# A change to a kernel

A Trainium2 kernel in Tile. Each change is traced through the code before it is run; then its result is given, and at the end why.

## The inputs

From the reference program:

~~~python
D_MODEL = 2048
BATCH = 1
SEQ = 256
DEPTH = 1
N_HEADS = 16
QK_NOPE_DIM = 128
ROPE_DIM = 64
V_HEAD_DIM = 128
Q_LORA_RANK = 512
KV_LORA_RANK = 512
MLA_WIDTH = N_HEADS * V_HEAD_DIM
CONV_WIDTH = D_MODEL
CONV_K = 3
ROPE_THETA = 10000.0
RMS_EPS = 1e-6
BLOCK_Q = 128
IN_SPLIT = [
    Q_LORA_RANK,
    KV_LORA_RANK,
    ROPE_DIM,
    MLA_WIDTH,
    CONV_WIDTH,
    CONV_WIDTH,
    CONV_WIDTH,
    CONV_WIDTH,
    D_MODEL,
    D_MODEL,
]
IN_TOTAL = sum(IN_SPLIT)
kernel_name = "hybrid_mla_shortconv_gated_merge"
_drawn_inputs = setup_inputs
def setup_inputs(seed: int = 0) -> dict:
    key = jax.random.key(seed)
    ks = jax.random.split(key, 16)
    f32 = jnp.float32
    def w(k, shape, fan_in):
        return jax.random.normal(k, shape, f32) * (fan_in ** -0.5)
    def gain(k, n):
        return 1.0 + 0.02 * jax.random.normal(k, (n,), f32)
    x = jax.random.normal(ks[0], (BATCH, SEQ, D_MODEL), f32)
    start = jax.random.randint(ks[1], (BATCH, 1), 0, 1024, dtype=jnp.int32)
    positions = start + jnp.arange(SEQ, dtype=jnp.int32)[None, :]
    return {
        "x": x,
        "positions": positions,
        "pre_norm_g": gain(ks[2], D_MODEL),
        "w_in": w(ks[3], (D_MODEL, IN_TOTAL), D_MODEL),
        "q_a_norm_g": gain(ks[4], Q_LORA_RANK),
        "w_q_b": w(ks[5], (Q_LORA_RANK, N_HEADS * (QK_NOPE_DIM + ROPE_DIM)), Q_LORA_RANK),
        "kv_a_norm_g": gain(ks[6], KV_LORA_RANK),
        "w_kv_b": w(ks[7], (KV_LORA_RANK, N_HEADS * (QK_NOPE_DIM + V_HEAD_DIM)), KV_LORA_RANK),
        "conv_w": w(ks[8], (CONV_K, CONV_WIDTH), CONV_K),
        "w_o_mla": w(ks[9], (MLA_WIDTH, D_MODEL), MLA_WIDTH),
        "w_o_conv": w(ks[10], (CONV_WIDTH, D_MODEL), CONV_WIDTH),
        "w_out": w(ks[11], (D_MODEL, D_MODEL), D_MODEL),
        "post_norm_g": gain(ks[12], D_MODEL),
    }
def setup_inputs(seed=0):
    import zlib
    import numpy as np
    out = dict(_drawn_inputs(seed))
    spreads = {}
    factors = {'q_a_norm_g': 8.0, 'kv_a_norm_g': 8.0, 'post_norm_g': 4.103}
    for name, (base, spread) in spreads.items():
        noise = np.random.default_rng([zlib.crc32(name.encode()), seed]).standard_normal(out[name].shape)
        drawn = base * np.exp(spread * noise) if base else spread * noise
        out[name] = __import__('jax').numpy.asarray(drawn.astype(out[name].dtype))
    for name, factor in factors.items():
        out[name] = (out[name] * factor).astype(out[name].dtype)
    return out
~~~

## The kernel

This version passes the check below.

~~~python
import math
from contextlib import ExitStack
import numpy as np
import concourse.bass as bass
import concourse.tile as tile
from concourse import mybir
from concourse._compat import with_exitstack
from concourse.masks import make_causal_mask, make_identity
F32 = mybir.dt.float32
F32R = mybir.dt.float32r
I32 = mybir.dt.int32
AF = mybir.ActivationFunctionType
ALU = mybir.AluOpType
PSUM = bass.MemoryType.PSUM
P = 128
S = 256
NT = S // P
D = 2048
KD = D // P
H = 16
DN = 128
DR = 64
DV = 128
R = 512
KR = R // P
HG = 2
NG = H // HG
EPS = 1e-6
SCALE = 1.0 / math.sqrt(DN + DR)
MASKED = -3e38
UNIT = 2048
LINE = 32
HALF = UNIT // 2
SQ = S // 4
XW = S + R
PV = {}
_at = 0
for _name, _n in (
    ("pre_g", KD), ("q_g", KR), ("kv_g", KR),
    ("cw0", KD), ("cw1", KD), ("cw2", KD), ("freq", 1), ("sign", 1),
):
    PV[_name] = (_at, _n)
    _at += _n
PV_N = _at
def _two_pi():
    from fractions import Fraction
    return Fraction("6.28318530717958647692528676655900576839433879875021164195")
def _parts_exact(bits, n):
    from fractions import Fraction
    x = _two_pi()
    out = []
    for _ in range(n):
        e = math.frexp(float(x))[1]
        q = Fraction(2) ** (e - bits)
        c = (x / q).__floor__() * q
        out.append(float(c))
        x -= c
    return out
FINE = _parts_exact(9, 7)
COARSE = _parts_exact(16, 3)
_terms = [(2.0**29 * c, 0, c) for c in FINE] + [(2.0**14 * c, 1, c) for c in FINE]
TERMS = [(w, c) for m, w, c in sorted(_terms, reverse=True) if m > 2.0**-29]
@with_exitstack
def tile_layer(ctx: ExitStack, tc: tile.TileContext, xw, x, pos, pvec, post_g, wc, wi, wkr, wqk, wrv, wsq, out):
    nc = tc.nc
    def matmul(*a, **kw):
        return tc.keep_in_program_order(nc.tensor.matmul(*a, **kw))
    def transpose(*a):
        return tc.keep_in_program_order(nc.tensor.transpose(*a))
    const = ctx.enter_context(tc.tile_pool(name="const", bufs=1))
    top = ctx.enter_context(tc.tile_pool(name="top", bufs=1, side="right"))
    ssq = top.tile([P, NT, LINE // 2], F32, name="ssq")
    part = top.tile([P, LINE], F32, name="part")[:, :NT]
    row_s = [top.tile([P, LINE], F32, name=f"fss{t}")[:, :1] for t in range(NT)]
    row_r = [top.tile([P, LINE], F32, name=f"frr{t}")[:, :1] for t in range(NT)]
    top.tile([P, 120], F32, name="top_pad")
    wpool = ctx.enter_context(tc.tile_pool(name="wpool", bufs=1))
    psum = ctx.enter_context(tc.tile_pool(name="psum", bufs=1, space=PSUM))
    plan = []
    def add(ap, width=UNIT):
        plan.append((ap, width))
        return len(plan) - 1
    n_wi = 0
    def add_wi():
        nonlocal n_wi
        n_wi += 1
        return add(wi[n_wi - 1])
    u_qa = [add(xw[i], 2 * XW) for i in range(KD // 2)]
    u_ckv = [add(wc[k]) for k in range(4)]
    u_kr = add(wkr, HALF)
    u_head, u_grp = [[0] * 5 for _ in range(H)], [[0, 0] for _ in range(NG)]
    order = []
    for h in range(H):
        g, second = divmod(h, HG)
        if h == 0:
            order += [(h, 0), (h, 1), (0, "a"), (0, "b"), (h, 2), (h, 3), (h, 4), (1, "a")]
        else:
            order += [(h, i) for i in range(5)]
            if g + 1 < NG:
                order.insert(-1, (g + 1, "ab"[second]))
    for i, j in order:
        if j == "a":
            u_grp[i][0] = add(wqk[i])
        elif j == "b":
            u_grp[i][1] = add(wrv[i], 3 * HALF // 2)
        else:
            u_head[i][j] = add_wi()
    u_d = [[[add(wsq[n, c, k]) for k in range(4)] for n in range(4)] for c in range(4)]
    u_out = [[add(wsq[4, c, k]) for k in range(4)] for c in range(4)]
    raws, splits, early = {}, {}, {}
    done = {"raw": 0, "split": 0}
    def load_raw(i):
        ap, w = plan[i]
        t = early.get(i)
        if t is None:
            t = wpool.tile([P, UNIT], F32, name=f"raw{i}", tag="raw", bufs=3)
        cuts = {0: (S, XW, 2 * XW), 1: (0, XW, 2 * XW), 2: (0, XW, 2 * XW)}.get(i, (0, w))
        for a, b in zip(cuts[:-1], cuts[1:]):
            nc.sync.dma_start(out=t[:, a:b], in_=ap[:, a:b])
        raws[i] = t
        if i == u_ckv[1]:
            tc.keep_in_program_order(nc.sync.dma_start(out=x_tok, in_=x))
    def split_unit(i):
        t, w = raws.pop(i), plan[i][1]
        parts = []
        if i == u_kr:
            t = t[:, :w].rearrange("p (k c) -> p k c", k=KD)
            for h in range(2):
                both = wpool.tile([P, HALF], F32R, name=f"whi{i}_{h}", tag="whi", bufs=5)
                both = both[:, :].rearrange("p (k j c) -> p k j c", k=KD // 2, j=2)
                ks = slice(h * KD // 2, (h + 1) * KD // 2)
                split_act(both[:, :, 0], both[:, :, 1], t[:, ks])
                parts.append(both.rearrange("p k j c -> p k (j c)"))
            splits[i] = parts
            return
        if i <= u_qa[-1]:
            hi, lo = (wpool.tile([P, HALF], F32R, name=f"{o}{i}", tag=o, bufs=5) for o in ("whi", "wlo"))
            for j in range(2):
                k, o = 2 * i + j, j * XW
                src = x_first if k == 0 else t[:, o : o + S]
                split_scaled(x_both, src, k)
                split_act(hi[:, j * R : (j + 1) * R], lo[:, j * R : (j + 1) * R], t[:, o + S : o + XW], True)
            splits[i] = [(hi, lo)]
            return
        for h in range(0, w, HALF):
            n = min(HALF, w - h)
            if u_out[3][0] <= i < u_out[3][3]:
                hi, lo = (op.tile([P, HALF], F32R, name=f"w{o}{i}_{h}") for o in ("hi", "lo"))
            else:
                hi = wpool.tile([P, HALF], F32R, name=f"whi{i}_{h}", tag="whi", bufs=5)
                lo = wpool.tile([P, HALF], F32R, name=f"wlo{i}_{h}", tag="wlo", bufs=5)
            split_act(hi[:, :n], lo[:, :n], t[:, h : h + n])
            parts.append((hi, lo))
        splits[i] = parts
    def ahead(i, raw=3, split=1):
        while done["raw"] < min(i + raw, len(plan)):
            load_raw(done["raw"])
            done["raw"] += 1
        while done["split"] < min(i + 1 + split, len(plan)):
            while done["raw"] <= done["split"]:
                load_raw(done["raw"])
                done["raw"] += 1
            split_unit(done["split"])
            done["split"] += 1
    def take(i):
        ahead(i)
        parts = splits.pop(i)
        def piece(j, n):
            o = j * n
            h, o = o // HALF, o % HALF
            return parts[h][0][:, o : o + n], parts[h][1][:, o : o + n]
        return piece
    def bank(name, tag="mm", bufs=4):
        return psum.tile([P, 512], F32, name=name, tag=tag, bufs=bufs)
    def product(ps, a, b, first, last):
        (ah, al), (bh, bl) = a, b
        matmul(ps, ah, bh, start=first, stop=False)
        matmul(ps, ah, bl, start=False, stop=False)
        matmul(ps, al, bh, start=False, stop=last)
    def halves(blocks):
        for ps, w, both, first, _ in blocks:
            matmul(ps[:, :], w[0], both, start=first, stop=False)
        for ps, w, both, _, last in blocks:
            matmul(ps[:, :S], w[1], both[:, :S], start=False, stop=last)
    def split_act(hi, lo, src, keep=False):
        a = nc.scalar.activation(hi, src, AF.Copy)
        b = nc.vector.tensor_tensor(lo, src, hi.bitcast(F32), op=ALU.subtract)
        if keep:
            tc.keep_in_program_order(a)
            tc.keep_in_program_order(b)
    pv = const.tile([P, -(-PV_N // LINE) * LINE + S], F32, name="pv")
    nc.scalar.dma_start(out=pv[:, :], in_=pvec)
    x_first = pv[:, -(-PV_N // LINE) * LINE :]
    def col(name, k=0):
        o, _ = PV[name]
        return pv[:, o + k : o + k + 1]
    ident = const.tile([P, P], F32, name="ident")
    make_identity(nc, ident[:, :])
    ones = const.tile([P, P], F32, name="ones")
    nc.gpsimd.memset(ones[:, :], 1.0)
    mhalf = const.tile([P, 1], F32, name="mhalf")
    nc.gpsimd.memset(mhalf[:, :], -0.5)
    hpi = const.tile([P, 1], F32, name="hpi")
    nc.gpsimd.memset(hpi[:, :], math.pi / 2)
    warm = const.tile([P, 1], F32, name="warm")
    nc.scalar.activation(warm[:, :], mhalf[:, :], AF.Sigmoid)
    idle = bank("idle", tag="sm", bufs=1)
    for _ in range(9):
        matmul(idle[:, :P], ones[:, :], ones[:, :], start=True, stop=True)
    const.tile([P, LINE - 8 + 112], F32, name="const_pad")
    cos_t = const.tile([P, S], F32, name="cos_t")
    sin_t = const.tile([P, S], F32, name="sin_t")
    r_x = const.tile([P, S], F32, name="r_x")
    r_both = const.tile([P, LINE], F32, name="r_both")
    r_col, r_sq = r_both[:, :NT], r_both[:, NT : 2 * NT]
    main = ctx.enter_context(ExitStack())
    hp = main.enter_context(tc.tile_pool(name="hp", bufs=1))
    x_both = hp.tile([P, KD, 2 * S], F32R, name="x_both")
    fstack = main.enter_context(ExitStack())
    fp = fstack.enter_context(tc.tile_pool(name="fp", bufs=1, side="right"))
    at_f = fp.tile([P, H, S], F32, name="at_f")
    cv_f = fp.tile([P, KD, S], F32, name="cv_f")
    bstack = main.enter_context(ExitStack())
    bp = bstack.enter_context(tc.tile_pool(name="bp", bufs=1, side="right"))
    qa = bp.tile([P, KR, 2 * S], F32R, name="qa")
    ckv = bp.tile([P, KR, 2 * S], F32R, name="ckv")
    kr = bp.tile([P, 2, S], F32R, name="kr")
    bp.tile([P, 4 * LINE], F32, name="bp_pad")
    mask = bp.tile([P, 3 * P], F32, name="mask")
    nc.gpsimd.memset(mask[:, :], 0.0)
    for o in (0, 2 * P):
        make_causal_mask(nc, mask[:, o : o + P], mask_val=MASKED)
    lat_f = {n: at_f[:, 4 * i : 4 * i + 4, :].rearrange("p (t k) s -> p t (k s)", t=NT) for i, n in enumerate(("qa", "ckv"))}
    kr_f, kr_g = at_f[:, 8, :], at_f[:, 9, :]
    x_tok = cv_f[:, :, :].rearrange("p (t k) s -> p t (k s)", t=NT)
    n = 2 * XW // S
    for i, area in enumerate((cv_f[:, :n, :], cv_f[:, n : 2 * n, :], at_f[:, H - n :, :])):
        early[u_qa[3 + i]] = area.rearrange("p k s -> p (k s)")
    def temp(name, shape=(P, S), dt=F32, bufs=2, tag=None):
        tag, n = tag or name.rstrip("0123456789_"), shape[-1]
        if n % LINE == 0:
            return bp.tile(list(shape), dt, name=name, tag=tag, bufs=bufs)
        return bp.tile([P, -(-n // LINE) * LINE], dt, name=name, tag=tag, bufs=bufs)[:, :n]
    def split_scaled(dst, src, k):
        if k == 0:
            a = nc.vector.tensor_scalar(dst[:, k, :S], src, col("pre_g", k), None, op0=ALU.mult)
        else:
            a = nc.scalar.activation(dst[:, k, :S], src, AF.Copy, scale=col("pre_g", k))
        tc.keep_in_program_order(a)
        tc.keep_in_program_order(
            nc.vector.scalar_tensor_tensor(
                dst[:, k, S:], src, col("pre_g", k), dst[:, k, :S].bitcast(F32), op0=ALU.mult, op1=ALU.subtract
            )
        )
    def squares(name, chunks):
        ss = temp(f"ss_{name}", (P, NT), tag="rms_s")
        for t, (src, junk) in enumerate(chunks):
            a = nc.scalar.activation(junk, src, AF.Square, accum_out=ss[:, t : t + 1])
            if name == "x":
                tc.keep_in_program_order(a)
        return ss
    def inverse_root(r, v):
        tc.keep_in_program_order(
            nc.gpsimd.tensor_tensor(r, v, mhalf[:, :].to_broadcast([P, NT]), op=ALU.pow)
        )
    def input_norm():
        ss = squares("x", [(x_tok[:, t, :], x_tok[:, t, :]) for t in range(NT)])
        v = temp("v_x", (P, NT), tag="rms_v")
        nc.vector.tensor_scalar(v[:, :], ss[:, :], 1.0 / D, EPS, op0=ALU.mult, op1=ALU.add)
        inverse_root(r_col[:, :], v[:, :])
        nc.vector.tensor_tensor(r_sq[:, :], r_col[:, :], r_col[:, :], op=ALU.mult)
        dgs = []
        for t in range(NT):
            dg = temp(f"dg{t}", (P, P), tag=f"rms_d{t}", bufs=1)
            nc.vector.tensor_scalar(dg[:, :], ident[:, :], r_col[:, t : t + 1], None, op0=ALU.mult)
            dgs.append(dg)
        return dgs
    def input_rows(dgs):
        rb = bank("rb", tag="sm", bufs=1)
        for t in range(NT):
            matmul(rb[:, t * P : (t + 1) * P], ones[:, :], dgs[t][:, :], start=True, stop=True)
        nc.scalar.activation(r_x[:, :], rb[:, :S], AF.Copy)
    def whole(dst, ps):
        t = temp("half")
        nc.scalar.activation(t[:, :], ps[:, S:], AF.Copy)
        nc.vector.tensor_tensor(dst, ps[:, :S], t[:, :], op=ALU.add)
    def rows(dst):
        nc.vector.tensor_tensor(dst, dst, r_x[:, :], op=ALU.mult)
    def project(u, name, both=x_both, **kw):
        w = take(u)
        ps = bank(name, **kw)
        halves([(ps, w(k, P), both[:, k, :], k == 0, k == KD - 1) for k in range(KD)])
        return ps
    def tables():
        pi = temp("ta_i", (P, SQ), I32, 1)
        for q in range(4):
            nc.gpsimd.dma_start(
                out=pi[32 * q : 32 * q + 32, :], in_=pos[:, SQ * q : SQ * (q + 1)].to_broadcast([32, SQ])
            )
        y, n1, n2, r = (temp(f"ta_{n}", (P, SQ), bufs=1) for n in "ymnr")
        def scale(*a, **kw):
            tc.keep_in_program_order(nc.gpsimd.tensor_scalar(*a, **kw))
        def minus(*a):
            tc.keep_in_program_order(nc.gpsimd.tensor_tensor(*a, op=ALU.subtract))
        tc.keep_in_program_order(nc.gpsimd.tensor_copy(y[:, :], pi[:, :]))
        scale(r[:, :], y[:, :], col("freq"), None, op0=ALU.mult)
        def less(r, n, c):
            scale(y[:, :], n[:, :], c, None, op0=ALU.mult)
            minus(r[:, :], r[:, :], y[:, :])
        inv = 1.0 / (2.0 * math.pi)
        big, small = 1.5 * 2.0**38, 1.5 * 2.0**23
        scale(y[:, :], r[:, :], inv, None, op0=ALU.mult)
        scale(n1[:, :], y[:, :], big, big, op0=ALU.add, op1=ALU.subtract)
        minus(n2[:, :], y[:, :], n1[:, :])
        scale(n2[:, :], n2[:, :], small, small, op0=ALU.add, op1=ALU.subtract)
        for w, c in TERMS:
            less(r, (n1, n2)[w], c)
        scale(n1[:, :], r[:, :], inv, small, op0=ALU.mult, op1=ALU.add)
        scale(n1[:, :], n1[:, :], small, None, op0=ALU.subtract)
        for c in COARSE:
            less(r, n1, c)
        yield
        lim = float(np.nextafter(np.float32(math.pi), np.float32(0)))
        tc.keep_in_program_order(nc.vector.tensor_scalar(r[:, :], r[:, :], lim, -lim, op0=ALU.min, op1=ALU.max))
        nc.vector.scalar_tensor_tensor(y[:, :], r[:, :], -1.0, r[:, :], op0=ALU.mult, op1=ALU.max)
        tc.keep_in_program_order(nc.scalar.activation(n2[:, :], r[:, :], AF.Sin))
        tc.keep_in_program_order(nc.scalar.activation(n1[:, :], y[:, :], AF.Sin, bias=hpi[:, :], scale=-1.0))
        yield
        for o in range(4):
            for q in range(4):
                to, ti = slice(32 * o, 32 * o + 32), slice(32 * q, 32 * q + 32)
                for dst, src in ((cos_t, n1), (sin_t, n2)):
                    tc.keep_in_program_order(nc.gpsimd.tensor_copy(dst[to, SQ * q : SQ * (q + 1)], src[ti, :]))
        yield
        tc.keep_in_program_order(
            nc.vector.tensor_scalar(sin_t[:, :], sin_t[:, :], col("sign"), None, op0=ALU.mult)
        )
        yield
    def rope(src, dst):
        a, b = temp("rp_a", bufs=1), temp("rp_b", bufs=1)
        nc.vector.tensor_tensor(a[:, :], src, cos_t[:, :], op=ALU.mult)
        for q in range(4):
            i, o = slice(32 * q, 32 * q + 32), slice(32 * (q ^ 1), 32 * (q ^ 1) + 32)
            nc.vector.tensor_tensor(b[o, :], src[i, :], sin_t[i, :], op=ALU.mult)
        nc.vector.tensor_tensor(dst, a[:, :], b[:, :], op=ALU.add)
    def latent_products(pss, k, w, wk):
        cols = [x_both[:, k, o : o + P] for o in (0, P, S, S + P)]
        wh, wl_ = w(wk, R)
        for i, ws, first, last in ((0, wh, True, False), (2, wh, False, False), (0, wl_, False, True)):
            for t in range(NT):
                matmul(
                    pss[t][:, :], cols[i + t], ws, start=first and k == 0, stop=last and k == KD - 1
                )
    def latent_norm(name, pss):
        f = lat_f[name]
        ss = squares(name, [(pss[t][:, :], f[:, t, :]) for t in range(NT)])
        v, r = temp(f"v_{name}", (P, NT), tag="rms_v"), temp(f"r_{name}", (P, NT), tag="rms_r")
        nc.vector.scalar_tensor_tensor(v[:, :], ss[:, :], 1.0 / R, r_sq[:, :], op0=ALU.mult, op1=ALU.mult)
        nc.vector.tensor_scalar(v[:, :], v[:, :], EPS, None, op0=ALU.add)
        inverse_root(r[:, :], v[:, :])
        nc.vector.tensor_tensor(r[:, :], r[:, :], r_col[:, :], op=ALU.mult)
        for t in range(NT):
            nc.scalar.activation(f[:, t, :], pss[t][:, :], AF.Copy, scale=r[:, t : t + 1])
    def latent_turn(name, both, g, tags):
        f = lat_f[name]
        for j2 in range(2):
            ps = bank(f"lt_{name}{j2}", tag=tags[j2], bufs=1)
            for j in range(2):
                for t in range(NT):
                    o, b = j * S + t * P, 2 * j2 + j
                    transpose(ps[:, o : o + P], f[:, t, b * P : (b + 1) * P], ident[:, :])
            for j in range(2):
                b, src = 2 * j2 + j, ps[:, j * S : (j + 1) * S]
                nc.scalar.activation(both[:, b, :S], src, AF.Copy, scale=col(g, b))
                nc.vector.scalar_tensor_tensor(
                    both[:, b, S:], src, col(g, b), both[:, b, :S].bitcast(F32), op0=ALU.mult, op1=ALU.subtract
                )
    table_parts = tables()
    next(table_parts)
    ps_q = [bank(f"qa{t}") for t in range(NT)]
    for i in range(KD // 2):
        ahead(u_qa[i], raw=3 + len(early), split=0)
        w = take(u_qa[i])
        for j in range(2):
            latent_products(ps_q, 2 * i + j, w, j)
    ps_c = [bank(f"ckv{t}") for t in range(NT)]
    for i in range(4):
        w = take(u_ckv[i])
        for k4 in range(4):
            latent_products(ps_c, 4 * i + k4, w, k4)
        if i == 0:
            next(table_parts)
        if i == 1:
            dg = input_norm()
            latent_norm("qa", ps_q)
            next(table_parts)
    ahead(u_kr)
    w = splits.pop(u_kr)
    ps = bank("kr")
    for k in range(KD):
        matmul(ps[:, :], w[k // 8][:, k % 8], x_both[:, k, :], start=k == 0, stop=k == KD - 1)
    input_rows(dg)
    latent_norm("ckv", ps_c)
    whole(kr_f, ps)
    nc.vector.tensor_copy(kr_g[:DR, :], kr_f[DR:, :])
    nc.vector.tensor_copy(kr_g[DR:, :], kr_f[:DR, :])
    nc.vector.tensor_tensor(kr_f, kr_f, kr_g, op=ALU.add)
    def key_rope():
        rows(kr_f)
        rope(kr_f, kr_f)
        split_act(kr[:, 0, :], kr[:, 1, :], kr_f)
    def pair(name, shape, bufs=1):
        return [temp(f"{name}_{n}", shape, F32R, bufs, tag=f"{name}_{n}") for n in ("hi", "lo")]
    groups = {}
    def narrow(name, w, j, src):
        ps = bank(name)
        halves([(ps, w(j * KR + k, P), src[:, k, :], k == 0, k == KR - 1) for k in range(KR)])
        f = temp("f")
        whole(f[:, :], ps)
        return f
    def into(dst, n, f):
        split_act(dst[0][:, n, :], dst[1][:, n, :], f[:, :])
    def group_a(g):
        qn, kn = pair("qn", (P, HG, S), 2), temp("kn", (P, 2, HG, S), F32R)
        w = take(u_grp[g][0])
        for j in range(HG):
            into(qn, j, narrow(f"qn{g}_{j}", w, j, qa))
        for j in range(HG):
            into((kn[:, 0], kn[:, 1]), j, narrow(f"kn{g}_{j}", w, HG + j, ckv))
        groups[g] = [qn, kn]
    def group_b(g):
        qr, vv = temp("qr", (P, HG, S), F32R), pair("vv", (P, NT, HG * DV), 2)
        w = take(u_grp[g][1])
        f = narrow(f"qr{g}", w, 0, qa)
        rope(f[:, :], f[:, :])
        for j in range(HG):
            own, other = (slice(DR * i, DR * i + DR) for i in (j, 1 - j))
            split_act(qr[own, j, :], qr[other, j, :], f[own, :])
        for t in range(NT):
            ps = bank(f"vv{g}_{t}")
            for k in range(KR):
                c = [ckv[:, k, o + t * P : o + (t + 1) * P] for o in (0, S)]
                product(ps[:, :S], c, w(2 + k, HG * DV), k == 0, k == KR - 1)
            split_act(vv[0][:, t, :], vv[1][:, t, :], ps[:, :S])
        groups[g] += [qr, vv]
    def scores(h):
        qn, kn, qr, _ = groups[h // HG]
        j = h % HG
        sc = bank(f"sc{h}", tag="sc", bufs=1)
        t0, t1 = slice(0, P), slice(P, S)
        mm = matmul
        o = sc[:, :S].rearrange("p (i k) -> p i k", i=2)
        mm(o, qn[0][:, j, t0], kn[:, :, j, :P], start=True, stop=False)
        mm(sc[:, :P], qn[1][:, j, t0], kn[:, 0, j, :P], start=False, stop=False)
        mm(o, qr[:, j, t0], kr[:, :, :P], start=False, stop=True)
        o = sc[:, S:]
        product(o, [a[:, j, t1] for a in qn], [kn[:, i, j, :] for i in range(2)], True, False)
        for i in range(2):
            mm(o, qr[:, j, t1], kr[:, i, :], start=False, stop=i == 1)
        if h == 0:
            temp("pad", (P, 3 * LINE), bufs=1)
        p = temp("p", (P, 3 * P), bufs=1)
        half = temp("sc_half", (P, P), bufs=1)
        nc.scalar.activation(half[:, :], sc[:, P:S], AF.Copy)
        nc.vector.tensor_tensor(p[:, :P], sc[:, :P], half[:, :], op=ALU.add)
        nc.vector.tensor_tensor(p[:, :P], p[:, :P], mask[:, :P], op=ALU.add)
        nc.vector.tensor_tensor(p[:, P:], sc[:, S:], mask[:, P:], op=ALU.add)
        mx, sm, rs = temp("mx", (P, NT)), temp("sm", (P, NT)), temp("rs", (P, NT))
        nb = temp("nb", (P, NT))
        for t in range(NT):
            o = slice(t * P, (2 * t + 1) * P)
            nc.vector.reduce_max(mx[:, t : t + 1], p[:, o], axis=mybir.AxisListType.X)
        nc.vector.tensor_scalar(nb[:, :], mx[:, :], -SCALE, None, op0=ALU.mult)
        for t in range(NT):
            o = slice(t * P, (2 * t + 1) * P)
            nc.scalar.activation(
                p[:, o], p[:, o], AF.Exp, bias=nb[:, t : t + 1], scale=SCALE,
                accum_out=sm[:, t : t + 1],
            )
        nc.vector.reciprocal(rs[:, :], sm[:, :])
        for t in range(NT):
            o = slice(t * P, (2 * t + 1) * P)
            nc.vector.tensor_scalar(p[:, o], p[:, o], rs[:, t : t + 1], None, op0=ALU.mult)
        return p
    def turn(h, p):
        tp = bank(f"tp{h}", tag="tp", bufs=1)
        for b in range(3):
            transpose(tp[:, b * P : (b + 1) * P], p[:, b * P : (b + 1) * P], ident[:, :])
        pt = temp("pt", (P, 2, 3 * P), F32R, 1)
        split_act(pt[:, 0, :], pt[:, 1, :], tp[:, : 3 * P])
        return pt
    def values(h, pt, sz):
        vv = groups[h // HG][3]
        j = h % HG
        o = bank(f"o{h}", tag="o", bufs=1)
        vs = slice(j * DV, (j + 1) * DV)
        both = o[:, :].rearrange("p (i q) -> p i q", i=2)
        mm = matmul
        mm(both, vv[0][:, 0, vs], pt[:, :, :S], start=True, stop=False)
        mm(o[:, :S], vv[1][:, 0, vs], pt[:, 0, :S], start=False, stop=False)
        mm(o[:, P:S], vv[1][:, 1, vs], pt[:, 0, S:], start=False, stop=False)
        mm(both[:, :, P:], vv[0][:, 1, vs], pt[:, :, S:], start=False, stop=True)
        whole(at_f[:, h, :], o)
        nc.vector.tensor_tensor(at_f[:, h, :], at_f[:, h, :], sz[:, :], op=ALU.mult)
    def silu(name, ps):
        f, s = temp("sl_f", bufs=1), temp(name, bufs=2 if name == "sz" else 1)
        whole(f[:, :], ps)
        rows(f[:, :])
        nc.scalar.activation(s[:, :], f[:, :], AF.Sigmoid)
        nc.vector.tensor_tensor(s[:, :], f[:, :], s[:, :], op=ALU.mult)
        return s
    def values_next(h):
        g, second = divmod(h, HG)
        if g + 1 < NG:
            (group_b if second else group_a)(g + 1)
    for h in range(H):
        uz, ug, ui, ub, uc = u_head[h]
        sz = silu("sz", project(uz, f"z{h}"))
        if h == 0:
            latent_turn("qa", qa, "q_g", ("tp", "o"))
            latent_turn("ckv", ckv, "kv_g", ("sm", "sc"))
            next(table_parts)
            key_rope()
        else:
            if h == 1:
                values(0, pt, sz0)
            p = scores(h)
        cg = temp("cg", bufs=1)
        whole(cg[:, :], project(ug, f"cg{h}"))
        rows(cg[:, :])
        if h == 0:
            group_a(0)
            group_b(0)
        u = temp("u", (P, S + 2), bufs=1)
        nc.gpsimd.memset(u[:, :2], 0.0)
        whole(u[:, 2:], project(ui, f"ci{h}"))
        nc.vector.tensor_tensor(u[:, 2:], u[:, 2:], cg[:, :], op=ALU.mult)
        rows(u[:, 2:])
        if h > 0:
            pt = turn(h, p)
        c = temp("c", bufs=1)
        nc.scalar.activation(c[:, :], u[:, :S], AF.Copy, scale=col("cw0", h))
        for i in (1, 2):
            nc.vector.scalar_tensor_tensor(
                c[:, :], u[:, i : i + S], col(f"cw{i}", h), c[:, :], op0=ALU.mult, op1=ALU.add
            )
        b = temp("b", bufs=1)
        whole(b[:, :], project(ub, f"b{h}"))
        nc.vector.tensor_tensor(c[:, :], b[:, :], c[:, :], op=ALU.mult)
        rows(c[:, :])
        if h > 0:
            values(h, pt, sz)
            values_next(h)
        else:
            p = scores(h)
        sg = silu("sg", project(uc, f"c{h}"))
        nc.vector.tensor_tensor(cv_f[:, h, :], c[:, :], sg[:, :], op=ALU.mult)
        if h == 0:
            values_next(h)
            pt, sz0 = turn(h, p), sz
    bstack.close()
    cp = main.enter_context(tc.tile_pool(name="cp", bufs=1))
    at_both = cp.tile([P, H, 2 * S], F32R, name="at_both")
    cv_both = cp.tile([P, KD, 2 * S], F32R, name="cv_both")
    dp = main.enter_context(tc.tile_pool(name="dp", bufs=1))
    def split_branch(both, f, i):
        for h in (4 * i, 4 * i + 2):
            hs = slice(h, h + 2)
            split_act(both[:, hs, :S], both[:, hs, S:], f[:, hs, :], True)
    def tokens(c, n, cols):
        pss = [bank(f"sq{c}_{n}_{t}") for t in range(NT)]
        for kk in range(4):
            w = take(u_d[c][n][kk])
            if c == 0 and n < 2:
                split_branch(*((at_both, at_f), (cv_both, cv_f))[n], kk)
            for t in range(NT):
                for k4 in range(4):
                    k = 4 * kk + k4
                    a = [cols[:, k, o + t * P : o + (t + 1) * P] for o in (0, S)]
                    product(pss[t][:, :], a, w(k4, 512), k == 0, k == KD - 1)
        return pss
    def wide(name, t, bufs=1):
        return dp.tile([P, 512], F32, name=f"{name}{t}", tag=f"{name}{t}", bufs=bufs)
    def features(c, m, m_both):
        for t in range(NT):
            tp = bank(f"mt{c}_{t}", tag=("tp", "o")[t], bufs=1)
            for j in range(4):
                transpose(tp[:, j * P : (j + 1) * P], m[t][:, j * P : (j + 1) * P], ident[:, :])
            ks, ts = slice(4 * c, 4 * c + 4), slice(t * P, (t + 1) * P)
            lo = slice(t * P + S, (t + 1) * P + S)
            split_act(m_both[:, ks, ts], m_both[:, ks, lo], tp[:, :].rearrange("p (k q) -> p k q", k=4))
    waiting = m_both = None
    for c in range(4):
        gates = []
        for n in range(2):
            pss = tokens(c, n, x_both)
            if c == 0 and n == 1:
                fstack.close()
                merged_pool = ctx.enter_context(tc.tile_pool(name="merged_pool", bufs=1, side="right"))
                m_both = merged_pool.tile([P, KD, 2 * S], F32R, name="m_both")
            if waiting is not None:
                features(c - 1, waiting, m_both)
                waiting = None
            sg = []
            for t in range(NT):
                g = wide(f"sg{n}_", t)
                nc.scalar.activation(g[:, :], pss[t][:, :], AF.Sigmoid, scale=r_col[:, t : t + 1])
                sg.append(g)
            gates.append(sg)
        m = gates[0]
        pss = tokens(c, 2, at_both)
        for t in range(NT):
            nc.vector.tensor_tensor(m[t][:, :], pss[t][:, :], m[t][:, :], op=ALU.mult)
        pss = tokens(c, 3, cv_both)
        for t in range(NT):
            y = gates[1][t]
            nc.vector.tensor_tensor(y[:, :], pss[t][:, :], y[:, :], op=ALU.mult)
            nc.vector.tensor_tensor(m[t][:, :], m[t][:, :], y[:, :], op=ALU.add)
        waiting = m
    def out_product(ps, t, w, kk):
        ts = slice(t * P, (t + 1) * P)
        for k4 in range(4):
            k = 4 * kk + k4
            product(ps[:, :], (m_both[:, k, ts], m_both[:, k, t * P + S : (t + 1) * P + S]), w(k4, 512), k == 0, k == KD - 1)
    def out_products(pss, w, kk):
        for t in range(NT):
            out_product(pss[t], t, w, kk)
    pss = [bank(f"out0_{t}") for t in range(NT)]
    out_products(pss, take(u_out[0][0]), 0)
    features(3, waiting, m_both)
    main.close()
    op = ctx.enter_context(tc.tile_pool(name="op", bufs=1))
    xr = op.tile([P, NT, D], F32, name="xr")
    og = op.tile([P, NT, D], F32, name="og")
    gb = op.tile([P, D], F32, name="gb")
    nc.scalar.dma_start(out=gb[:, :], in_=post_g.to_broadcast([P, D]))
    nc.scalar.dma_start(out=xr[:, :, :], in_=x)
    def out_block(c, t, ps):
        cs = slice(512 * c, 512 * c + 512)
        junk = op.tile([P, 512], F32, name=f"junk{c}_{t}", tag="junk", bufs=2)
        nc.scalar.activation(junk[:, :], ps[:, :], AF.Square, accum_out=ssq[:, t, c : c + 1])
        if c == 3:
            rr = row_norm(t)
        nc.vector.tensor_tensor(og[:, t, cs], ps[:, :], gb[:, cs], op=ALU.mult)
        return rr if c == 3 else None
    last = []
    def row_norm(t):
        ss, rr = row_s[t], row_r[t]
        nc.vector.scalar_tensor_tensor(
            ss[:, :], ssq[:, t, 3:4], 1.0 / D, part[:, t : t + 1], op0=ALU.mult, op1=ALU.add
        )
        nc.gpsimd.tensor_tensor(rr[:, :], ss[:, :], mhalf[:, :], op=ALU.pow)
        return rr
    def finish(t, rr):
        for a, b in ((0, 256), (256, 512), (512, 1024), (1024, 1536), (1536, 2048)):
            cs = slice(a, b)
            nc.vector.scalar_tensor_tensor(
                og[:, t, cs], og[:, t, cs], rr[:, 0:1], xr[:, t, cs], op0=ALU.mult, op1=ALU.add
            )
            nc.sync.dma_start(out=out[t * P : (t + 1) * P, cs], in_=og[:, t, cs])
    for c in range(3):
        if c:
            pss = [bank(f"out{c}_{t}") for t in range(NT)]
        for kk in range(0 if c else 1, 4):
            out_products(pss, take(u_out[c][kk]), kk)
        for t in range(NT):
            out_block(c, t, pss[t])
    nc.vector.reduce_sum(part[:, :], ssq[:, :, :3], axis=mybir.AxisListType.X)
    nc.vector.tensor_scalar(part[:, :], part[:, :], 1.0 / D, EPS, op0=ALU.mult, op1=ALU.add)
    pss = [bank(f"out3_{t}") for t in range(NT)]
    for t in range(NT):
        for kk in range(4):
            if t == 0:
                last.append(take(u_out[3][kk]))
            out_product(pss[t], t, last[kk], kk)
        finish(t, out_block(3, t, pss[t]))
def _cols(w):
    k, n = w.shape
    return np.ascontiguousarray(
        w.reshape(k // P, P, n // P, P).transpose(2, 1, 0, 3)
    ).reshape(n // P, P, k)
def _feat(v):
    return v.reshape(-1, P).T
def kernel(x, positions, pre_norm_g, w_in, q_a_norm_g, w_q_b, kv_a_norm_g, w_kv_b,
           conv_w, w_o_mla, w_o_conv, w_out, post_norm_g):
    import concourse.bacc as bacc
    from concourse.bass_utils import run_bass_kernel_spmd
    arr = lambda a: np.asarray(a)
    x, w_in, w_q_b, w_kv_b = arr(x), arr(w_in), arr(w_q_b), arr(w_kv_b)
    conv_w, w_o_mla, w_o_conv, w_out = arr(conv_w), arr(w_o_mla), arr(w_o_conv), arr(w_out)
    x2 = x.reshape(S, D)
    sizes = [R, R, DR, D, D, D, D, D, D, D]
    cuts = np.cumsum([0] + sizes)
    q_a, c_kv, k_r, z, c_in, b_g, c_g, z_c, g_m, g_c = (
        w_in[:, a:b] for a, b in zip(cuts[:-1], cuts[1:])
    )
    heads = np.stack([_cols(z), _cols(c_g), _cols(c_in), _cols(b_g), _cols(z_c)], axis=1)
    wi = heads.reshape(-1, P, D)
    wq = w_q_b.reshape(R, H, DN + DR)
    wkv = w_kv_b.reshape(R, H, DN + DV)
    def grouped(w):
        w = _cols(np.ascontiguousarray(w).reshape(R, -1)).reshape(NG, -1, P, R)
        return np.ascontiguousarray(w.transpose(0, 2, 1, 3)).reshape(NG, P, -1)
    wv = np.ascontiguousarray(wkv[:, :, DN:]).reshape(KR, P, NG, HG * DV)
    wv = np.ascontiguousarray(wv.transpose(2, 1, 0, 3)).reshape(NG, P, -1)
    wqk = np.concatenate([grouped(wq[:, :, :DN]), grouped(wkv[:, :, :DN])], axis=2)
    wrv = np.concatenate([grouped(wq[:, :, DN:]), wv], axis=2)
    freq = (10000.0 ** (-np.arange(0, DR, 2) / DR)).astype(np.float32)
    pv = np.zeros((P, PV_N), np.float32)
    cols = {
        "pre_g": _feat(arr(pre_norm_g)), "q_g": _feat(arr(q_a_norm_g)), "kv_g": _feat(arr(kv_a_norm_g)),
        "cw0": _feat(conv_w[0]), "cw1": _feat(conv_w[1]), "cw2": _feat(conv_w[2]),
        "freq": np.tile(freq, 4)[:, None],
        "sign": np.repeat(np.array([1, -1, 1, -1], np.float32), 32)[:, None],
    }
    for name, (o, n) in PV.items():
        pv[:, o : o + n] = cols[name]
    xt = x2.T.reshape(KD, P, S)
    arrays = {
        "xw": np.concatenate([xt, q_a.reshape(KD, P, R)], axis=2).reshape(
            KD // 2, 2, P, XW
        ).transpose(0, 2, 1, 3).reshape(KD // 2, P, 2 * XW),
        "x": np.ascontiguousarray(x2.reshape(NT, P, D).transpose(1, 0, 2)),
        "pos": arr(positions).reshape(1, S),
        "pvec": np.concatenate([pv, np.zeros((P, -PV_N % LINE), np.float32), xt[0]], axis=1),
        "post_g": arr(post_norm_g).reshape(1, D),
        "wc": c_kv.reshape(4, 4, P, R).transpose(0, 2, 1, 3).reshape(4, P, UNIT),
        "wi": wi,
        "wkr": np.ascontiguousarray(k_r.reshape(KD, P, DR).transpose(1, 0, 2)).reshape(P, KD * DR),
        "wqk": np.ascontiguousarray(wqk),
        "wrv": np.ascontiguousarray(wrv),
        "wsq": np.stack([
            w.reshape(4, 4, P, 4, 512).transpose(3, 0, 2, 1, 4).reshape(4, 4, P, UNIT)
            for w in (g_m, g_c, w_o_mla, w_o_conv, w_out)
        ]),
    }
    nc = bacc.Bacc("TRN2", target_bir_lowering=False, num_devices=1)
    ins, args = {}, []
    for name, a in arrays.items():
        ins[f"{name}_dram"] = a
        args.append(
            nc.dram_tensor(f"{name}_dram", a.shape, mybir.dt.from_np(a.dtype), kind="ExternalInput").ap()
        )
    args.append(nc.dram_tensor("out_dram", (S, D), F32, kind="ExternalOutput").ap())
    with tile.TileContext(nc, schedule_with_timeline_sim=True) as tc:
        tile_layer(tc, *args)
    r = run_bass_kernel_spmd(nc, [ins], core_ids=[0])
    return r.results[0]["out_dram"].reshape(1, S, D)
~~~

## The check

Each version is built for the chip and then run in the instruction-level simulator with its race detector on. The run must end, and the outputs must be finite and agree with the reference within bounds. A version can fail by a data race, a semaphore race, a deadlock, NaN or inf, wrong values, a read of memory that it has not written, or a refusal by the build. The simulator fills memory that was never written with NaN and refuses most reads of bytes that still belong to an earlier tile. Tile gives a tile its slot at its first write; tiles of one tag take their slots in the order in which the code first writes them, while other ready work may be reordered; a deadlock over slots is found when the kernel is built.

## Change 1, to the kernel above

~~~diff
--- before.py
+++ after.py
@@ -37,7 +37,7 @@
 _at = 0
 for _name, _n in (
     ("pre_g", KD), ("q_g", KR), ("kv_g", KR),
-    ("cw0", KD), ("cw1", KD), ("cw2", KD), ("freq", 1), ("sign", 1),
+    ("freq", 1), ("sign", 1),
 ):
     PV[_name] = (_at, _n)
     _at += _n
@@ -61,7 +61,7 @@
 _terms = [(2.0**29 * c, 0, c) for c in FINE] + [(2.0**14 * c, 1, c) for c in FINE]
 TERMS = [(w, c) for m, w, c in sorted(_terms, reverse=True) if m > 2.0**-29]
 @with_exitstack
-def tile_layer(ctx: ExitStack, tc: tile.TileContext, xw, x, pos, pvec, post_g, wc, wi, wkr, wqk, wrv, wsq, out):
+def tile_layer(ctx: ExitStack, tc: tile.TileContext, xw, x, pos, pvec, post_g, wc, wz, wcv, wkr, wqk, wrv, cwr, wsq, out):
     nc = tc.nc
     def matmul(*a, **kw):
         return tc.keep_in_program_order(nc.tensor.matmul(*a, **kw))
@@ -80,11 +80,6 @@
     def add(ap, width=UNIT):
         plan.append((ap, width))
         return len(plan) - 1
-    n_wi = 0
-    def add_wi():
-        nonlocal n_wi
-        n_wi += 1
-        return add(wi[n_wi - 1])
     u_qa = [add(xw[i], 2 * XW) for i in range(KD // 2)]
     u_ckv = [add(wc[k]) for k in range(4)]
     u_kr = add(wkr, HALF)
@@ -104,7 +99,7 @@
         elif j == "b":
             u_grp[i][1] = add(wrv[i], 3 * HALF // 2)
         else:
-            u_head[i][j] = add_wi()
+            u_head[i][j] = add(wcv[i, j - 1] if j else wz[i])
     u_d = [[[add(wsq[n, c, k]) for k in range(4)] for n in range(4)] for c in range(4)]
     u_out = [[add(wsq[4, c, k]) for k in range(4)] for c in range(4)]
     raws, splits, early = {}, {}, {}
@@ -204,7 +199,7 @@
     nc.gpsimd.memset(hpi[:, :], math.pi / 2)
     warm = const.tile([P, 1], F32, name="warm")
     nc.scalar.activation(warm[:, :], mhalf[:, :], AF.Sigmoid)
-    idle = bank("idle", tag="sm", bufs=1)
+    idle = bank("idle", tag="st", bufs=1)
     for _ in range(9):
         matmul(idle[:, :P], ones[:, :], ones[:, :], start=True, stop=True)
     const.tile([P, LINE - 8 + 112], F32, name="const_pad")
@@ -276,7 +271,7 @@
             dgs.append(dg)
         return dgs
     def input_rows(dgs):
-        rb = bank("rb", tag="sm", bufs=1)
+        rb = bank("rb", tag="st", bufs=1)
         for t in range(NT):
             matmul(rb[:, t * P : (t + 1) * P], ones[:, :], dgs[t][:, :], start=True, stop=True)
         nc.scalar.activation(r_x[:, :], rb[:, :S], AF.Copy)
@@ -364,7 +359,7 @@
     def latent_turn(name, both, g, tags):
         f = lat_f[name]
         for j2 in range(2):
-            ps = bank(f"lt_{name}{j2}", tag=tags[j2], bufs=1)
+            ps = bank(f"lt_{name}{j2}", tag=tags[j2][0], bufs=tags[j2][1])
             for j in range(2):
                 for t in range(NT):
                     o, b = j * S + t * P, 2 * j2 + j
@@ -429,7 +424,7 @@
             into((kn[:, 0], kn[:, 1]), j, narrow(f"kn{g}_{j}", w, HG + j, ckv))
         groups[g] = [qn, kn]
     def group_b(g):
-        qr, vv = temp("qr", (P, HG, S), F32R), pair("vv", (P, NT, HG * DV), 2)
+        qr, vv = temp("qr", (P, HG, S), F32R, 1), pair("vv", (P, NT, HG * DV))
         w = take(u_grp[g][1])
         f = narrow(f"qr{g}", w, 0, qa)
         rope(f[:, :], f[:, :])
@@ -446,7 +441,7 @@
     def scores(h):
         qn, kn, qr, _ = groups[h // HG]
         j = h % HG
-        sc = bank(f"sc{h}", tag="sc", bufs=1)
+        sc = bank(f"sc{h}", tag="st", bufs=1)
         t0, t1 = slice(0, P), slice(P, S)
         mm = matmul
         o = sc[:, :S].rearrange("p (i k) -> p i k", i=2)
@@ -483,7 +478,7 @@
             nc.vector.tensor_scalar(p[:, o], p[:, o], rs[:, t : t + 1], None, op0=ALU.mult)
         return p
     def turn(h, p):
-        tp = bank(f"tp{h}", tag="tp", bufs=1)
+        tp = bank(f"tp{h}", tag="st", bufs=1)
         for b in range(3):
             transpose(tp[:, b * P : (b + 1) * P], p[:, b * P : (b + 1) * P], ident[:, :])
         pt = temp("pt", (P, 2, 3 * P), F32R, 1)
@@ -503,7 +498,7 @@
         whole(at_f[:, h, :], o)
         nc.vector.tensor_tensor(at_f[:, h, :], at_f[:, h, :], sz[:, :], op=ALU.mult)
     def silu(name, ps):
-        f, s = temp("sl_f", bufs=1), temp(name, bufs=2 if name == "sz" else 1)
+        f, s = temp("sl_f", bufs=1), temp(name)
         whole(f[:, :], ps)
         rows(f[:, :])
         nc.scalar.activation(s[:, :], f[:, :], AF.Sigmoid)
@@ -513,48 +508,77 @@
         g, second = divmod(h, HG)
         if g + 1 < NG:
             (group_b if second else group_a)(g + 1)
+    cv_t = cv_f[:, :, :].rearrange("p (j t k) s -> p j t (k s)", j=4, t=NT)
+    cv_ps = {}
+    def channels(h, i):
+        if i == 0:
+            cv_ps["now"] = [bank(f"cv{h}_{t}", tag="cv", bufs=2) for t in range(NT)]
+        w = take(u_head[h][1 + i])
+        for t in range(NT):
+            for k4 in range(4):
+                k = 4 * i + k4
+                a = [x_both[:, k, o + t * P : o + (t + 1) * P] for o in (0, S)]
+                product(cv_ps["now"][t][:, :], a, w(k4, 512), k == 0, k == KD - 1)
+        if i == 3:
+            channels_done(*divmod(h, 4))
+    def channels_done(j, n):
+        for t in range(NT):
+            ps, r = cv_ps["now"][t], r_col[:, t : t + 1]
+            w, u = cv_w[:, t, :], cv_t[:, j, t, :]
+            if n == 0:
+                nc.scalar.activation(w, ps[:, :], AF.Sigmoid, scale=r)
+            if n == 2:
+                nc.scalar.activation(u, ps[:, :], AF.Copy, scale=r)
+            else:
+                dst = u if n == 3 else w
+                nc.vector.scalar_tensor_tensor(dst, ps[:, :], r, dst, op0=ALU.mult, op1=ALU.mult)
+        if n < 3:
+            return
+        for t in (1, 0):
+            u, y = cv_t[:, j, t, :], cv_t[:, j, t, :]
+            moved = {}
+            for d in (1, 2):
+                m = temp(f"mv{d}", (P, 512), bufs=1, tag=f"mv{d}x")
+                if t:
+                    nc.gpsimd.dma_start(out=m[:d, :], in_=cv_t[P - d :, j, 0, :])
+                else:
+                    nc.gpsimd.memset(m[:d, :], 0.0)
+                nc.gpsimd.dma_start(out=m[d:, :], in_=u[: P - d, :])
+                moved[d] = m
+            for d in (0, 1, 2):
+                cw = temp("cw", (P, 512), bufs=2)
+                nc.gpsimd.dma_start(out=cw[:, :], in_=cwr[2 - d : 3 - d, 512 * j : 512 * (j + 1)].to_broadcast([P, 512]))
+                a = moved[d][:, :] if d else u
+                nc.vector.tensor_tensor(a, a, cw[:, :], op=ALU.mult)
+                if d:
+                    nc.vector.tensor_tensor(y, y, a, op=ALU.add)
+            nc.vector.tensor_tensor(y, y, cv_w[:, t, :], op=ALU.mult)
+    cv_w = bp.tile([P, NT, 512], F32, name="cv_w")
     for h in range(H):
-        uz, ug, ui, ub, uc = u_head[h]
-        sz = silu("sz", project(uz, f"z{h}"))
+        sz = silu("sz", project(u_head[h][0], f"z{h}"))
         if h == 0:
-            latent_turn("qa", qa, "q_g", ("tp", "o"))
-            latent_turn("ckv", ckv, "kv_g", ("sm", "sc"))
+            latent_turn("qa", qa, "q_g", (("st", 1), ("o", 1)))
+            latent_turn("ckv", ckv, "kv_g", (("cv", 2), ("cv", 2)))
             next(table_parts)
             key_rope()
         else:
             if h == 1:
                 values(0, pt, sz0)
             p = scores(h)
-        cg = temp("cg", bufs=1)
-        whole(cg[:, :], project(ug, f"cg{h}"))
-        rows(cg[:, :])
+        channels(h, 0)
         if h == 0:
             group_a(0)
             group_b(0)
-        u = temp("u", (P, S + 2), bufs=1)
-        nc.gpsimd.memset(u[:, :2], 0.0)
-        whole(u[:, 2:], project(ui, f"ci{h}"))
-        nc.vector.tensor_tensor(u[:, 2:], u[:, 2:], cg[:, :], op=ALU.mult)
-        rows(u[:, 2:])
+        channels(h, 1)
         if h > 0:
             pt = turn(h, p)
-        c = temp("c", bufs=1)
-        nc.scalar.activation(c[:, :], u[:, :S], AF.Copy, scale=col("cw0", h))
-        for i in (1, 2):
-            nc.vector.scalar_tensor_tensor(
-                c[:, :], u[:, i : i + S], col(f"cw{i}", h), c[:, :], op0=ALU.mult, op1=ALU.add
-            )
-        b = temp("b", bufs=1)
-        whole(b[:, :], project(ub, f"b{h}"))
-        nc.vector.tensor_tensor(c[:, :], b[:, :], c[:, :], op=ALU.mult)
-        rows(c[:, :])
+        channels(h, 2)
         if h > 0:
             values(h, pt, sz)
             values_next(h)
         else:
             p = scores(h)
-        sg = silu("sg", project(uc, f"c{h}"))
-        nc.vector.tensor_tensor(cv_f[:, h, :], c[:, :], sg[:, :], op=ALU.mult)
+        channels(h, 3)
         if h == 0:
             values_next(h)
             pt, sz0 = turn(h, p), sz
@@ -563,16 +587,28 @@
     at_both = cp.tile([P, H, 2 * S], F32R, name="at_both")
     cv_both = cp.tile([P, KD, 2 * S], F32R, name="cv_both")
     dp = main.enter_context(tc.tile_pool(name="dp", bufs=1))
-    def split_branch(both, f, i):
+    def split_branch(i):
         for h in (4 * i, 4 * i + 2):
             hs = slice(h, h + 2)
-            split_act(both[:, hs, :S], both[:, hs, S:], f[:, hs, :], True)
+            split_act(at_both[:, hs, :S], at_both[:, hs, S:], at_f[:, hs, :], True)
+    def turn_branch(i):
+        j, t = divmod(i, NT)
+        turned(f"ct{i}", cv_t[:, j, t, :], cv_both, j, t)
+    def turned(name, src, both, c, t):
+        tp = bank(name, tag=("st", "o")[t], bufs=1)
+        for j in range(4):
+            transpose(tp[:, j * P : (j + 1) * P], src[:, j * P : (j + 1) * P], ident[:, :])
+        ks, ts = slice(4 * c, 4 * c + 4), slice(t * P, (t + 1) * P)
+        lo = slice(t * P + S, (t + 1) * P + S)
+        split_act(both[:, ks, ts], both[:, ks, lo], tp[:, :].rearrange("p (k q) -> p k q", k=4))
     def tokens(c, n, cols):
         pss = [bank(f"sq{c}_{n}_{t}") for t in range(NT)]
         for kk in range(4):
             w = take(u_d[c][n][kk])
-            if c == 0 and n < 2:
-                split_branch(*((at_both, at_f), (cv_both, cv_f))[n], kk)
+            if c == 0 and n == 0:
+                split_branch(kk)
+            if c == 0 and n in (1, 2):
+                turn_branch(4 * (n - 1) + kk)
             for t in range(NT):
                 for k4 in range(4):
                     k = 4 * kk + k4
@@ -583,21 +619,12 @@
         return dp.tile([P, 512], F32, name=f"{name}{t}", tag=f"{name}{t}", bufs=bufs)
     def features(c, m, m_both):
         for t in range(NT):
-            tp = bank(f"mt{c}_{t}", tag=("tp", "o")[t], bufs=1)
-            for j in range(4):
-                transpose(tp[:, j * P : (j + 1) * P], m[t][:, j * P : (j + 1) * P], ident[:, :])
-            ks, ts = slice(4 * c, 4 * c + 4), slice(t * P, (t + 1) * P)
-            lo = slice(t * P + S, (t + 1) * P + S)
-            split_act(m_both[:, ks, ts], m_both[:, ks, lo], tp[:, :].rearrange("p (k q) -> p k q", k=4))
+            turned(f"mt{c}_{t}", m[t], m_both, c, t)
     waiting = m_both = None
     for c in range(4):
         gates = []
         for n in range(2):
             pss = tokens(c, n, x_both)
-            if c == 0 and n == 1:
-                fstack.close()
-                merged_pool = ctx.enter_context(tc.tile_pool(name="merged_pool", bufs=1, side="right"))
-                m_both = merged_pool.tile([P, KD, 2 * S], F32R, name="m_both")
             if waiting is not None:
                 features(c - 1, waiting, m_both)
                 waiting = None
@@ -609,6 +636,10 @@
             gates.append(sg)
         m = gates[0]
         pss = tokens(c, 2, at_both)
+        if c == 0:
+            fstack.close()
+            merged_pool = ctx.enter_context(tc.tile_pool(name="merged_pool", bufs=1, side="right"))
+            m_both = merged_pool.tile([P, KD, 2 * S], F32R, name="m_both")
         for t in range(NT):
             nc.vector.tensor_tensor(m[t][:, :], pss[t][:, :], m[t][:, :], op=ALU.mult)
         pss = tokens(c, 3, cv_both)
@@ -694,8 +725,6 @@
     q_a, c_kv, k_r, z, c_in, b_g, c_g, z_c, g_m, g_c = (
         w_in[:, a:b] for a, b in zip(cuts[:-1], cuts[1:])
     )
-    heads = np.stack([_cols(z), _cols(c_g), _cols(c_in), _cols(b_g), _cols(z_c)], axis=1)
-    wi = heads.reshape(-1, P, D)
     wq = w_q_b.reshape(R, H, DN + DR)
     wkv = w_kv_b.reshape(R, H, DN + DV)
     def grouped(w):
@@ -709,7 +738,6 @@
     pv = np.zeros((P, PV_N), np.float32)
     cols = {
         "pre_g": _feat(arr(pre_norm_g)), "q_g": _feat(arr(q_a_norm_g)), "kv_g": _feat(arr(kv_a_norm_g)),
-        "cw0": _feat(conv_w[0]), "cw1": _feat(conv_w[1]), "cw2": _feat(conv_w[2]),
         "freq": np.tile(freq, 4)[:, None],
         "sign": np.repeat(np.array([1, -1, 1, -1], np.float32), 32)[:, None],
     }
@@ -725,10 +753,15 @@
         "pvec": np.concatenate([pv, np.zeros((P, -PV_N % LINE), np.float32), xt[0]], axis=1),
         "post_g": arr(post_norm_g).reshape(1, D),
         "wc": c_kv.reshape(4, 4, P, R).transpose(0, 2, 1, 3).reshape(4, P, UNIT),
-        "wi": wi,
+        "wz": _cols(z),
+        "wcv": np.stack([
+            w.reshape(4, 4, P, 4, 512).transpose(3, 0, 2, 1, 4).reshape(4, 4, P, UNIT)
+            for w in (z_c, b_g, c_g, c_in)
+        ], axis=1).reshape(H, 4, P, UNIT),
         "wkr": np.ascontiguousarray(k_r.reshape(KD, P, DR).transpose(1, 0, 2)).reshape(P, KD * DR),
         "wqk": np.ascontiguousarray(wqk),
         "wrv": np.ascontiguousarray(wrv),
+        "cwr": np.ascontiguousarray(conv_w),
         "wsq": np.stack([
             w.reshape(4, 4, P, 4, 512).transpose(3, 0, 2, 1, 4).reshape(4, 4, P, UNIT)
             for w in (g_m, g_c, w_o_mla, w_o_conv, w_out)
~~~

### Trace

**Step 1. The hunks in order.**
- `PV` loses cw0, cw1, cw2.
- The signature swaps `wi` for `wz`, `wcv` and adds `cwr`.
- `u_head` units come from `wz[i]` or `wcv[i, j - 1]`.
- `idle`, `rb`, `sc`, `tp` move to PSUM tag "st", 1 buffer.
- `latent_turn` takes (tag, bufs) pairs.
- `qr` and `vv` drop to one buffer.
- `channels` and `channels_done` replace the per-head convolution. They use PSUM tag "cv" (2), tiles `cv_w`, `mv1x`, `mv2x`, `cw`, and view `cv_t` of `cv_f`.
- `turn_branch` and `turned` transpose the conv branch. `fstack.close()` moves behind `tokens(c, 2, at_both)`.
- The host builds `wz`, `wcv`, `cwr`.

**Step 2. Host arrays.** Do positions match? The dict gives xw, x, pos, pvec, post_g, wc, wz, wcv, wkr, wqk, wrv, cwr, wsq, the order of the signature. PV_N is 16+4+4+1+1 = 26, padded to 32; `x_first` starts at column 32 and `pvec` is 32+256 wide. The `pv` tile is 288 wide. These agree.

**Step 3. Weight indices.** For each of (z_c, b_g, c_g, c_in), the reshape and transpose give (column block, kk, p, k4, 512). The stack on axis 1 and reshape make row h = 4·block + which. So h=0 is z_c block 0, h=7 is c_in block 1, h=15 is c_in block 3. `channels(h, i)` uses unit 1+i = `wcv[h, i]` with k = 4i+k4. `divmod(h, 4)` gives (j, n) = (block, which). Correct.

**Step 4. Order of units.** The plan for h=0 is (0,0),(0,1),a0,b0,(0,2),(0,3),(0,4),a1. The code takes z, channels 0, group_a, group_b, channels 1, 2, 3, then `values_next(0)`. For h=7 the plan puts "b" of group 4 before (7,4), and the code calls `values_next` before `channels(h, 3)`. For h=15 there is no next group. Each unit is 2048 wide, two whi/wlo pairs; two units make 4 of 5 slots.

**Step 5. PSUM banks.** mm 4 + st 1 + o 1 + cv 2 = 8, which fills PSUM. Could "st" lock up? Its order is idle, rb, lt_qa0, sc0, tp0, sc1, tp1, and so on. At h=0 `scores(0)` has its sc read into `half` and `p` before `turn(0)` transposes `p`. At h=1 sc1 needs tp0 drained by `split_act`, which needs no later PE work. The bank cycles without a circle. "cv" carries lt_ckv0, lt_ckv1, then cv0_0, cv0_1; each head's pair is opened at i=0 and drained at i=3. Nothing else takes "cv" between. Each head's "cv" bank holds one accumulation group with start only at k=0, so no second `first_mm` clears its bits while the group is open, as the Trainium skill's PSUM page demands.

**Step 6. Single-buffered qr and vv.** `group_b(1)` runs at h=1 after `values(1, ...)`, and `scores(1)` and `values(0)` precede it. `group_b(g+1)` always runs at odd h = 2g+1, past the last use of group g. qn and kn keep two buffers, needed because `group_a(g+1)` runs at even h. No reader is left behind.

**Step 7. Values in `channels_done`.** n=0: w = sigmoid(r·ps), then the else branch gives w = ps·r·w, the silu. n=1: w = b·silu. n=2: u = r·c_g. n=3: dst = u, u = c_in·r·u. Each projection gets r once; `r_col` was written in `input_norm`. The operands are one PSUM tensor, one SBUF tensor and a [P,1] scalar, all starting at partition 0, legal for VectorE.

**Step 8. The shift.** t=1 first: m[:d] comes from `cv_t[P - d :, j, 0, :]`, tile 0's last d tokens, not yet overwritten because t=0 follows. m[d:] is u[:P-d]. For t=0 m[:d] is zeroed from partition 0. Is u read before d=0 multiplies it in place? The four DMAs are earlier in program order, and the overlap is tracked as write after read with a wait on completion. Row 2-d of `cwr` pairs cw2 with d=0 and cw0 with d=2, the former u[:, i:i+S] order. Then y = cw2·u + m1·cw1 + m2·cw0, times w. All 128 rows of m are written: d plus 128-d. No DMA casts or touches PSUM, and a one-row broadcast source may repeat.

**Step 9. Slots of mv and cw.** mv1x for t=0 waits for the t=1 add, which waits on cw loads issued earlier. cw has 2 slots for three uses; the third waits for the first or the second multiply, whichever frees its slot first, the first itself waiting only on u's shift DMAs. It advances.

**Step 10. Aliases in cv_f.** The early raw areas and `x_tok` share those bytes, but `input_norm` ends its reads at u_ckv[1]. The first `cv_t` write is at h=2.

**Step 11. Conv branch into D.** `turn_branch(4 * (n - 1) + kk)` covers i=0..3 at n=1 and 4..7 at n=2, so every (j,t). `cv_both` is read at n=3. Feature index k = 4j+j' and token slice t·P match `product`. `split_branch` covers all heads at n=0. `fstack.close()` comes after the last `cv_t` read, and `m_both` is first written at c=1. Closing later is consistent.

**Step 12. Space while bp is open.** Bytes per partition:
- top: 1248. const: 1152+1024+96+544+3072+128 = 6016.
- wpool: 65536. hp: 32768. fp: 32768.
- bp fixed: 8192+8192+2048+512+1536 = 20480.
- temps: rms 768+1024, ta 1280, half 2048, rope 2048, f 2048, qn 8192, kn 8192, qr 2048, vv 4096, p 1536, pad 384, sc_half 512, four small ones 1024, pt 3072, sl_f 1024, sz 2048 = 41344; plus cv_w, mv, cw 12288 = 53632.

The sum is 212448. The Trainium skill's SBUF page gives about 208 KiB usable, leaving about 400 bytes. The passing D phase had 1248+6272+65536+32768+32768+65536+8192 = 212320, so this total is 128 above a proven one. It fits unless the builder reserves more than that, which the printed lines do not show. In the new D phase the sum is 212064, less than before.

**Step 13. Weighing.** No order, index or initialisation fault was found. The riskiest new access is the in-place `cv_t` update beside shift DMAs of the same bytes; the t order `(1, 0)` and tracked dependencies close it. The residual risk is the tight SBUF total. The forecast is a pass.

Verdict before the run: it passes the check (chance of passing: 80 in 100).

### Result

The version passed the check.

## Why change 1 passed

A near version deadlocked:

~~~text
DeadlockException: Deadlock detected!
Tile mv2_2038 (needed by I-2039, InstDMACopy from kernel.py::543) is waiting for a slot of tag 'mv' of pool 'bp' (bufs=1); all of that tag's slots are held by mv1_2035.
Tile cw_2059 (needed by I-2060, InstDMACopy from kernel.py::550) is waiting for a slot of tag 'cw' (without tag= or offset=, a tile's tag is its name) of pool 'bp' (bufs=2); all of that tag's slots are held by cw_2041, cw_2048.
Tile whi48_1024_2500 (needed by I-2502, InstActivation from kernel.py::181) is waiting for a slot of tag 'whi' of pool 'wpool' (bufs=5); all of that tag's slots are held by whi46_0_2382, whi46_1024_2386, whi47_0_2462, whi47_1024_2466, whi48_0_2496.
[cut]
~~~

From that version to this one:

~~~diff
--- before.py
+++ after.py
@@ -539,5 +539,5 @@
             moved = {}
             for d in (1, 2):
-                m = temp(f"mv{d}", (P, 512), bufs=1)
+                m = temp(f"mv{d}", (P, 512), bufs=1, tag=f"mv{d}x")
                 if t:
                     nc.gpsimd.dma_start(out=m[:d, :], in_=cv_t[P - d :, j, 0, :])
~~~

The place most open to failure is the pair `moved[1]`, `moved[2]`. Both tiles must be live together. `temp` sets `tag = tag or name.rstrip("0123456789_")`, so without a tag `mv1` and `mv2` both become `mv`, with `bufs=1`. The line `m = temp(f"mv{d}", (P, 512), bufs=1, tag=f"mv{d}x")` passes an explicit tag, which is not stripped, so each shift owns a slot.

The near version shows the alternative: `mv2_2038` waits for a slot of tag `mv`, held by `mv1_2035`. By the code, `mv1` is free only after `tensor_tensor(y, y, a)`. That add comes after the d=0 multiply that overwrites `u`, and this multiply must follow the copy of old `u` into `mv2`. The circle closes. `cw_2059`, the third `cw` tile, waits for slots held by `cw_2041`, whose reader is the blocked d=0 multiply, and `cw_2048`, whose reader is the d=1 multiply. By the code that second multiply needs neither `mv2` nor `u`, and the printed lines do not show why its slot is still held. The `whi` wait is likely further fallout.

The rule is that tiles of one tag share `bufs` slots and a slot is freed after its tile's last use. It comes from Tile's slot allocation and the message, with the tag name from the code. That deadlock is found at build, so no program reaches a chip. The pass settles nothing about the chip (not run).

The trace in hindsight. The forecast was right. Step 9 decided it: it followed `mv1x` and `cw` to an end, but never said why the two shifts need separate tags, nor quoted the `temp` line that would strip the digits.

Step 9 is false in "itself waiting only on u's shift DMAs": the first multiply also waits for its own `cw` load and for the write of `u`. Step 4 is false in "Each unit is 2048 wide": the "b" units are `3 * HALF // 2` = 1536 wide, though they still take two whi/wlo pairs, so its slot count stands. Step 10 is false in "The early raw areas and `x_tok` share those bytes": two of the three areas lie in `cv_f`, the third in `at_f`.

Step 12 recounts correctly: 212448, about 400 spare, 212320 before. Its open doubt, a larger reserve by the builder, is settled by the pass, as is the slot progress of steps 5 and 9.

To carry over. When a helper derives a pool tag by stripping digits from a name, work out the final tag of each tile made in a loop, and compare the number live together, up to the last reader, with `bufs`.
